# A change to a kernel

A Trainium2 kernel in raw Bass. Each change is traced through the code before it is run; then its result is given, and at the end why.

## The inputs

From the reference program:

~~~python
D_MODEL = 1024
BATCH = 1
SEQ = 512
DEPTH = 2
DEC_BATCH = 8
DEC_SEQ = 4
PAST_LEN = 4096
PAGE_SIZE = 128
HEAD_DIM = 64
SSD_WIDTH = D_MODEL // 2
SSD_HEADS = SSD_WIDTH // HEAD_DIM
SSD_HEAD_DIM = HEAD_DIM
SSD_GROUPS = 2
SSD_STATE = 128
SSD_CONV = 4
SSD_CONV_CH = SSD_WIDTH + 2 * SSD_GROUPS * SSD_STATE
SSD_CHUNK = 128
GLA_WIDTH = D_MODEL // 4
GLA_HEADS = GLA_WIDTH // HEAD_DIM
GLA_DV = HEAD_DIM
GLA_DK = HEAD_DIM // 2
GLA_GATE_RANK = 16
GLA_TAU = 16.0
GLA_CHUNK = 64
MLA_WIDTH = D_MODEL - SSD_WIDTH - GLA_WIDTH
MLA_HEADS = MLA_WIDTH // HEAD_DIM
MLA_NOPE = HEAD_DIM
MLA_ROPE = HEAD_DIM // 2
MLA_DV = HEAD_DIM
MLA_Q_LORA = 192
MLA_KV_LORA = 128
MLA_SCALE = (MLA_NOPE + MLA_ROPE) ** -0.5
ROPE_THETA = 10000.0
Q_BLOCK = 128
D_FF = 2816
FFN_CONV = 3
PLE_DIM = 256
DN_ALPHA = (2 * DEPTH) ** 0.25
DN_BETA = (8 * DEPTH) ** -0.25
IN_COLS = sum(IN_SPLITS)
kernel_name = "hymba_ssd_gla_mla_deepnorm_step"
~~~

The reference program's inputs, by name, type and shape:

~~~text
x_prompt: float32 [1, 512, 1024]
x_sample: float32 [8, 4, 1024]
cache_kv_latent: float32 [2, 320, 128, 128]
cache_k_rope: float32 [2, 320, 128, 32]
state_ssm: float32 [2, 8, 8, 64, 128]
state_ssm_conv: float32 [2, 8, 3, 1024]
state_gla: float32 [2, 8, 4, 32, 64]
state_ffn_conv: float32 [2, 8, 2, 2816]
page_table: int32 [8, 32]
p_prompt: float32 [2, 1, 512, 256]
p_sample: float32 [2, 8, 4, 256]
ln_in_g: float32 [1024]
ln_in_b: float32 [1024]
w_in: float32 [2, 1024, 2680]
ssd_conv_w: float32 [2, 4, 1024]
ssd_conv_b: float32 [2, 1024]
ssd_dt_bias: float32 [2, 8]
ssd_a_log: float32 [2, 8]
ssd_d: float32 [2, 8]
ssd_norm_g: float32 [2, 512]
gla_gate_w: float32 [2, 16, 128]
gla_gate_b: float32 [2, 128]
gla_norm_g: float32 [2, 64]
mla_q_norm_g: float32 [2, 192]
mla_w_uq: float32 [2, 192, 384]
mla_kv_norm_g: float32 [2, 128]
mla_w_uk: float32 [2, 128, 4, 64]
mla_w_uv: float32 [2, 128, 4, 64]
w_out: float32 [2, 1024, 1024]
ln1_g: float32 [2, 1024]
ln1_b: float32 [2, 1024]
ffn_w_up: float32 [2, 1024, 5632]
ffn_conv_w: float32 [2, 3, 2816]
ffn_conv_b: float32 [2, 2816]
ffn_w_down: float32 [2, 2816, 1024]
ple_w_proj: float32 [2, 256, 1024]
ple_w_gate: float32 [2, 1024, 1024]
ln2_g: float32 [2, 1024]
ln2_b: float32 [2, 1024]
~~~

## The kernel

This version passes the check below. Parts that the changes do not touch are left out, as marked.

~~~python
from contextlib import ExitStack
import concourse.bass as bass
from concourse import mybir
F32 = mybir.dt.float32
F32R = mybir.dt.float32r
I32 = mybir.dt.int32
U32 = mybir.dt.uint32
ALU = mybir.AluOpType
ACT = mybir.ActivationFunctionType
AX = mybir.AxisListType
P = 128
D = 1024
SEQ, NSEQ, LDEC = 512, 8, 4
DEPTH = 2
NS = NSEQ * LDEC
T = SEQ + NS
HALF = T // 2
KD = D // P
PT = SEQ // P
TT = PT + 1
# ... lines 21 to 27 left out
SCALE_MLA = (64 + 32) ** -0.5
ALPHA = (2 * DEPTH) ** 0.25
SH, SP_, SN = 8, 64, 128
# ... lines 31 to 38 left out
J_Z, J_Q, J_K, J_V, J_R, J_CQ, J_CKV, J_KR, J_KS, J_MISC = 0, 4, 5, 6, 8, 10, 11, 12, 13, 14
# ... lines 40 to 51 left out
CONST, NCONST = const_layout()
def host_constants():
    import numpy as np
    c = np.zeros((P, NCONST), np.float32)
    def put(name, a):
        lo, hi = CONST[name]
# ... lines 58 to 104 left out
def build(nc, a, o):
    pe, dve, act, pool = nc.tensor, nc.vector, nc.scalar, nc.gpsimd
    ctx = ExitStack()
    with ctx:
# ... lines 109 to 120 left out
        def sem(name):
            s = scopes[1].enter_context(nc.semaphore(name))
            this_stage.append(s)
            return s
# ... lines 125 to 137 left out
        proj = big[:, 0:15 * T].rearrange("p (j t) -> p j t", j=15)
# ... lines 139 to 143 left out
        mixT = sb("mixT", [P, KD, T])
        arena = sb("arena", [P, 2 * (RUN * R + RUN * RD)])
# ... lines 146 to 148 left out
        hst = sb("hst", [P, 512])
# ... lines 150 to 156 left out
        ps = ctx.enter_context(nc.psum_tensor("ps", [P, 8, 512], F32))
# ... lines 158 to 164 left out
        def C(name, rows=P):
            lo, hi = CONST[name]
            return cst[0:rows, lo:hi]
        ident = C("ident")
        sel = C("sel").rearrange("p (h m) -> p h m", h=4)
        def halves(bank, rows=P):
            return ps[0:rows, bank:bank + 2, 0:HALF]
        def two(ap):
            return ap.rearrange("p (h t) -> p h t", h=2)
        def col(k, row):
            return par[:, k, row:row + 1]
        W_CONV, B_CONV, G1, B1, G2, B2, ROW_A, ROW_B = 24, 28, 29, 30, 31, 32, 33, 34
# ... lines 177 to 185 left out
        def store(eng, dst, src):
            eng.dma_start(dst, src).then_inc(stored, 16)
            stores[0] += 16
        def start_load(eng, slot, pieces):
            for dst, src in pieces:
                eng.dma_start(dst, src).then_inc(ring_full[slot], 16)
# ... lines 192 to 251 left out
        def high_x(dst, src, s_high):
            for k in range(KD):
                act.activation(dst[:, k], src[:, k], ACT.Copy).then_inc(s_high, 1)
        def low_x(e, dst, src, high, s_high, s_low):
            for k in range(KD):
                e.wait_ge(s_high, k + 1)
                dve.tensor_tensor(dst[:, k], src[:, k], high[:, k].bitcast(F32), ALU.subtract).then_inc(s_low, 1)
# ... lines 259 to 268 left out
        def layer_norm(tag, gain, bias):
            new_stage()
            s_mean, s_ctr, s_sq, s_var, s_rstd, s_nrm, s_out = (
                sem(f"{tag}_{n}") for n in ("mean", "ctr", "sq", "var", "rstd", "nrm", "out"))
            sq = arena[:, 0:KD * T].rearrange("p (j t) -> p j t", j=KD)
            rstd = arena[:, KD * T:(KD + 1) * T]
            lv = arena[:, (KD + 1) * T:(KD + 2) * T]
            with nc.Block() as block:
# ... lines 277 to 290 left out
                def _(e):
                    e.wait_ge(s_mean, 1)
                    for k in range(KD):
                        dve.tensor_tensor(two(xT[:, k]), two(xT[:, k]), halves(0), ALU.subtract).then_inc(s_ctr, 1)
# ... lines 295 to 300 left out
                def _(e):
                    for k in range(KD):
                        e.wait_ge(s_ctr, k + 1)
                        act.activation(sq[:, k], xT[:, k], ACT.Square).then_inc(s_sq, 1)
                    e.wait_ge(s_var, 1)
                    act.activation(two(lv), halves(2), ACT.Ln, bias=C("eps_ln"))
                    e.drain()
                    act.activation(rstd, lv, ACT.Exp, scale=-0.5).then_inc(s_rstd, 1)
                    for k in range(KD):
                        e.wait_ge(s_nrm, k + 1)
                        act.activation(xT[:, k], xT[:, k], ACT.Identity, bias=bias(k)).then_inc(s_out, 1)
# ... lines 312 to 315 left out
        s_const, s_x, s_pg = sem("const_in"), sem("x_in"), sem("pages_in")
        s_tr, s_ev, s_idx = sem("x_transposed"), sem("x_kept"), sem("idx_ready")
        with nc.Block() as block:
# ... lines 319 to 324 left out
            def _(e):
# ... lines 326 to 335 left out
                e.wait_ge(s_tr, 2 * TT + 1)
                act.activation(lncol, ps[:, 6, 0:16].rearrange("p (k r) -> p k r", k=KD), ACT.Copy).then_inc(s_ev, 1)
                e.wait_ge(s_tr, 2 * TT + 2)
                act.activation(pagef[:, 32:40], ps[0:32, 7, 0:NSEQ], ACT.Copy).then_inc(s_ev, 1)
                e.wait_ge(s_ev, 2 * TT + 2)
            @block.tensor
            def _(e):
# ... lines 343 to 357 left out
                pe.transpose(ps[0:32, 7, 0:NSEQ], pagef[0:NSEQ, 0:32], ident[0:NSEQ, 0:NSEQ]).then_inc(s_tr, 1)
                e.wait_ge(s_ev, 2 * TT + 2)
                pe.matmul(ps[:, 7, 0:NSEQ], C("pgsel", 32), pagef[:, 32:40], start=True, stop=True).then_inc(s_tr, 1)
            @block.vector
            def _(e):
# ... lines 363 to 365 left out
                e.wait_ge(s_tr, 2 * TT + 3)
                dve.tensor_scalar(idx[:, :], ps[:, 7, 0:NSEQ], 4.0, C("quarter"), ALU.mult, ALU.add).then_inc(s_idx, 1)
# ... lines 368 to 376 left out
        dt_, la, cum, etot, wdt, tv, te = (sm(40 + 40 * i) for i in range(7))
# ... lines 378 to 383 left out
        with nc.Fori(0, DEPTH) as L:
            rows_a = mixT[:, :, :].rearrange("p j t -> p (j t)")[0:35, 0:D]
            s_rows, s_ptr, s_pev, s_w = sem("rows_in"), sem("par_transposed"), sem("par_kept"), sem("small_weights_in")
            with nc.Block() as block:
                @block.sync
                def _(e):
                    n = 0
                    for dst, src in [
# ... lines 392 to 407 left out
                        e.dma_start(dst, src, allow_slow_non_contiguous=True).then_inc(s_rows, 16)
# ... lines 409 to 413 left out
                def _(e):
# ... lines 415 to 434 left out
                    e.drain()
# ... lines 436 to 452 left out
            s_kept, s_cnv, s_xc = sem("proj_kept"), sem("conv_done"), sem("conv_silu")
            s_seed, s_rtr, s_rev = sem("conv_seeded"), sem("convrows_transposed"), sem("convrows_kept")
# ... lines 455 to 457 left out
            s_craw = sem("convrows_packed")
            s_wh, s_wl, s_xh, s_xl = (sem(f"in_{n}") for n in ("w_high", "w_low", "x_high", "x_low"))
            crow_s = arena[0:24, 3072:4096]
            with nc.Block() as block:
# ... lines 462 to 494 left out
                def _(e):
# ... lines 496 to 502 left out
                    for i, (t, c0, w, kind, j) in enumerate(PROJ_TILES):
# ... lines 504 to 513 left out
                        else:
                            dst = proj[0:w, j if kind != "z" else J_Z + j]
# ... lines 516 to 524 left out
                    e.drain()
# ... lines 526 to 541 left out
                def _(e):
                    low_x(e, xl_in, xT, xh_in, s_xh, s_xl)
                    dve.memset(F[:, :, 0:3], 0.0).then_inc(s_seed, 1)
                    for k in range(KD):
                        dve.tensor_copy(F[:, k, 3 + SEQ:].rearrange("p (b r) -> p b r", b=NSEQ)[:, :, 0:3],
                                        par[:, k, 0:24].rearrange("p (b r) -> p b r", b=NSEQ)).then_inc(s_seed, 1)
                    e.wait_ge(s_seed, 1 + KD)
                    for k in range(KD):
# ... lines 550 to 553 left out
                        dve.tensor_scalar(ac, F[:, k, 0:FO], col(k, W_CONV), col(k, B_CONV), ALU.mult, ALU.add)
                        for w in range(1, 4):
                            e.drain()
                            last = dve.scalar_tensor_tensor(out=ac, in0=F[:, k, w:w + FO], scalar=col(k, W_CONV + w),
                                                            in1=ac, op0=ALU.mult, op1=ALU.add)
                        last.then_inc(s_cnv, 1)
                    e.wait_ge(s_cnv, KD)
            new_stage()
            n_all = [(c * P, P) for c in range(PT)] + [(SEQ, NS)]
            s_dtt, s_dts, s_dte, s_cum, s_cumk = (sem(f"dt_{n}") for n in ("raw", "step", "exp", "cum", "kept"))
            s_tok, s_xw, s_bt, s_sc, s_ms, s_bc, s_dm, s_ec, s_e, s_se, s_cp, s_y, s_yev, s_u, s_hst = (
                sem(f"ssd_{n}") for n in ("tok", "xw", "bt", "scores", "masked", "cumrow", "diff", "expcum", "decay",
                                          "weighted", "cdecay", "y", "y_kept", "update", "state"))
# ... lines 567 to 579 stand in the diff
            st = Ff[:, 0:4096].rearrange("p (q n) -> p q n", q=32)
            finbuf = arena[:, 9728:10240]
            with nc.Block() as block:
                @block.sync
                def _(e):
                    for b in range(NSEQ):
                        e.dma_start(st[:, 4 * b:4 * b + 4, :],
                                    a["state_ssm"][L, b].rearrange("(g h) p n -> (h p) g n", h=2)).then_inc(s_stin, 16)
                    e.wait_ge(s_fink, 1)
                    store(e, o["ssm_prompt"][L, 0].rearrange("(g h) p n -> (h p) g n", h=2),
                          finbuf.rearrange("p (g n) -> p g n", g=4))
                    e.wait_ge(s_upk, 32)
# ... lines 592 to 594 left out
                def _(e):
                    for j, (t0, n) in enumerate(n_all):
                        last = pe.transpose(ps[0:n, 7, 32 * j:32 * j + 32], proj[M_DT:M_DT + 32, J_MISC, t0:t0 + n],
                                            ident[M_DT:M_DT + 32, M_DT:M_DT + 32])
                    last.then_inc(s_dtt, 1)
                    e.wait_ge(s_dts, 3)
                    la4 = la[:, 0:PT, :].rearrange("p j h -> p (j h)")
                    pe.matmul(ps[:, 7, 160:192], C("tri"), la4, start=True, stop=True)
                    pe.matmul(ps[:, 7, 192:224], C("ones"), la4, start=True, stop=True)
                    pe.matmul(ps[0:NS, 7, 224:232], C("trib", NS), la[0:NS, PT, :], start=True, stop=True)
# ... lines 605 to 611 stand in the diff
                            e.wait_ge(s_bt, c)
                        for k in range(4):
                            pe.transpose(ps[0:n, 0, k * P:(k + 1) * P], xc[:, k, cols], ident)
                        for k in range(2):
                            last = pe.transpose(ps[0:n, 1, k * P:(k + 1) * P], xc[:, 4 + k, cols], ident)
                        last.then_inc(s_tok, 1)
                        if c:
                            e.wait_ge(s_ms, c)
                        for g in range(2):
                            last = pe.matmul(ps[0:n, 2, g * n:(g + 1) * n], xc[:, 4 + g, cols], xc[:, 6 + g, cols],
                                             start=True, stop=True)
                        last.then_inc(s_sc, 1)
                        if c:
                            e.wait_ge(s_dm, c)
                            e.wait_ge(s_ec, c)
                        tri = C("tri") if n == P else C("trib", NS)
                        for h in range(SH):
# ... lines 629 to 634 stand in the diff
                        if c < PT:
# ... lines 636 to 647 stand in the diff
                        e.wait_ge(s_bt, c + 1)
# ... lines 649 to 665 stand in the diff
                            c0 = (h // 2) * NS + b * LDEC
# ... lines 667 to 703 stand in the diff
                    e.wait_ge(s_dtt, 1)
                    raw = ps[:, 7, 0:160].rearrange("p (j h) -> p j h", j=TT)
                    dve.tensor_tensor(tv[:, 0:PT, :], raw[:, 0:PT, 0:8], dtb.unsqueeze(1).to_broadcast([P, PT, 8]),
                                      ALU.add)
                    dve.tensor_tensor(tv[0:NS, PT, :], raw[0:NS, PT, 0:8], dtb[0:NS], ALU.add)
                    e.drain()
                    dve.scalar_tensor_tensor(out=te, in0=tv, scalar=-1.0, in1=tv, op0=ALU.mult, op1=ALU.max
                                             ).then_inc(s_dts, 1)
                    e.wait_ge(s_dte, 1)
                    dve.scalar_tensor_tensor(out=dt_, in0=tv, scalar=0.0, in1=te, op0=ALU.max, op1=ALU.add
                                             ).then_inc(s_dts, 1)
                    e.wait_ge(s_dts, 2)
                    dve.scalar_tensor_tensor(out=la, in0=dt_, scalar=-1.0,
                                             in1=aexp.unsqueeze(1).to_broadcast([P, TT, 8]),
                                             op0=ALU.mult, op1=ALU.mult).then_inc(s_dts, 1)
                    e.wait_ge(s_cum, 1)
                    for j, rows, src in [(slice(0, PT), P, slice(160, 192)), (slice(PT, TT), NS, slice(224, 232))]:
                        w = src.stop - src.start
                        dve.tensor_copy(cum[0:rows, j, :], ps[0:rows, 7, src].rearrange("p (j h) -> p j h", h=8))
                        dve.tensor_copy(etot[0:rows, j, :],
                                        ps[0:rows, 7, src.start + (32 if w == 32 else 8):
                                           src.stop + (32 if w == 32 else 8)].rearrange("p (j h) -> p j h", h=8))
                    e.drain()
                    dve.tensor_tensor(te, etot, cum, ALU.subtract).then_inc(s_cumk, 1)
# ... lines 728 to 747 stand in the diff
                        if c:
                            e.wait_ge(s_e, c)
                        for h in range(SH):
# ... lines 751 to 796 stand in the diff
                    act.activation(te, te, ACT.Exp, scale=-1.0)
                    e.drain()
                    act.activation(te, te, ACT.Ln, bias=1.0).then_inc(s_dte, 1)
                    e.wait_ge(s_cumk, 1)
                    act.activation(te, te, ACT.Exp).then_inc(s_cumk, 1)
                    act.activation(etot, etot, ACT.Exp).then_inc(s_cumk, 1)
# ... lines 803 to 811 stand in the diff
                        for g in range(2):
                            last = act.activation(EC[:, 4 * g:4 * g + 4],
                                                  ps[:, 3 + g, 0:4 * n].rearrange("p (h t) -> p h t", h=4), ACT.Exp)
                        last.then_inc(s_ec, 1)
# ... lines 816 to 854 stand in the diff
            s_lg, s_lu, s_ls, s_le, s_b, s_d, s_ex, s_q = (
                sem(f"gla_{n}") for n in ("logit", "logit_kept", "abs", "softplus", "cumsum", "rest", "exps", "qk"))
            s_gs, s_df, s_ge, s_pk, s_pr, s_at, s_ab, s_vt, s_vk, s_vm, s_gu, s_st, s_o, s_ok = (
                sem(f"glat_{n}") for n in ("state_in", "diff", "decay", "times_k", "times_q", "att", "att_spread",
                                           "tok", "tok_kept", "vmask", "update", "states", "out", "out_kept"))
            s_gq, s_gm, s_gr, s_gn = (sem(f"glan_{n}") for n in ("squared", "sumsq", "rstd", "normed"))
            gl, gb, geb, ged, gqs, gke = (arena[:, i * T:(i + 1) * T] for i in range(6))
            gqm = arena[:, 6 * T:10 * T].rearrange("p (h t) -> p h t", h=4)
            gp = [arena[:, 5440:7488], arena[:, 7488:9536]]
# ... lines 864 to 871 left out
            NCH = SEQ // GC
            b_tok, b_att, b_upd, b_out = (2, 6), (3, 7), (4, 0), (5, 1)
            gtiles = [(j * P, P, GC) for j in range(PT)] + [(SEQ, NS, LDEC)]
            with nc.Block() as block:
# ... lines 876 to 884 left out
                def _(e):
# ... lines 886 to 890 left out
                    def tokens(j):
                        t0, n, cw = gtiles[j]
# ... lines 893 to 896 left out
                        pe.transpose(ps[0:n, b_tok[j % 2], 256:384], gke[:, t0:t0 + n], ident).then_inc(s_vt, 1)
                    tokens(0)
                    for j, (t0, n, cw) in enumerate(gtiles):
                        nch, i2 = n // cw, j % 2
# ... lines 901 to 941 left out
                    sq = arena[:, 5440:5440 + 2 * T].rearrange("p (k t) -> p k t", k=2)
# ... lines 943 to 948 left out
                def _(e):
                    e.wait_ge(s_lg, 1)
                    act.activation(two(gl), halves(0), ACT.Identity, bias=par[:, 5, ROW_A:ROW_A + 1]).then_inc(s_lu, 1)
                    e.wait_ge(s_ls, 1)
                    act.activation(geb, ged, ACT.Exp, scale=-1.0)
                    e.drain()
                    act.activation(ged, geb, ACT.Ln, bias=1.0).then_inc(s_le, 1)
# ... lines 956 to 959 left out
                    act.activation(gat[:, NCH:NCH + NSEQ],
                                   gb[:, SEQ:T].rearrange("p (c i) -> p c i", i=LDEC)[:, :, LDEC - 1],
                                   ACT.Exp).then_inc(s_ex, 1)
                    e.wait_ge(s_d, 1)
                    act.activation(ged, ged, ACT.Exp).then_inc(s_ex, 1)
                    def decays(j):
                        t0, n, cw = gtiles[j]
                        e.wait_ge(s_df, j + 1)
                        act.activation(gp[j % 2][:, 0:n * cw], gp[j % 2][:, 0:n * cw], ACT.Exp).then_inc(s_ge, 1)
                    def tokens(j):
                        n, i2 = gtiles[j][1], j % 2
# ... lines 971 to 973 left out
                        act.activation(gvt[i2][0:n], ps[0:n, b_tok[i2], 0:256], ACT.Copy).then_inc(s_vk, 1)
                        act.activation(gkt[i2][0:n], ps[0:n, b_tok[i2], 256:384], ACT.Copy).then_inc(s_vk, 1)
# ... lines 976 to 989 left out
                    e.wait_ge(s_ok, TT)
                    e.wait_ge(s_at, TT)
                    act.activation(arena[:, 5440:5440 + 2 * T], mixT[:, 4:6, :].rearrange("p j t -> p (j t)"),
                                   ACT.Square).then_inc(s_gq, 1)
                    e.wait_ge(s_gm, 1)
                    rst = arena[:, 7488:7488 + 2 * T].rearrange("p (k t) -> p k t", k=2)
                    for k in range(2):
                        act.activation(two(rst[:, k]), halves(2 * k), ACT.Ln, bias=C("eps_rms"))
                    e.drain()
                    act.activation(rst, rst, ACT.Exp, scale=-0.5).then_inc(s_gr, 1)
                @block.vector
                def _(e):
# ... lines 1002 to 1006 left out
                    e.drain()
                    dve.tensor_scalar(gl, gl, 1.0 / 16.0, None, ALU.mult)
                    e.drain()
                    dve.tensor_tensor_scan(out=gb, data0=C("reset"), data1=gl, initial=0.0, op0=ALU.mult,
                                           op1=ALU.add).then_inc(s_b, 1)
# ... lines 1012 to 1018 left out
                    dve.tensor_scalar(gqs, proj[:, J_Q], 32 ** -0.5, None, ALU.mult).then_inc(s_q, 1)
# ... lines 1020 to 1022 left out
                    e.drain()
# ... lines 1024 to 1028 left out
                    dve.tensor_tensor(gke, proj[:, J_K], ged, ALU.mult).then_inc(s_q, 1)
                    def differences(j):
                        t0, n, cw = gtiles[j]
# ... lines 1032 to 1039 left out
                        e.drain()
                        dve.tensor_scalar(g, g, 0.0, None, ALU.min).then_inc(s_df, 1)
                    def times_queries(j):
                        t0, n, cw = gtiles[j]
# ... lines 1044 to 1049 left out
                    def states(j):
                        e.wait_ge(s_gu, j + 1)
                        u3 = ps[:, b_upd[j % 2], :].rearrange("p (c v) -> p c v", c=8)
                        if j < PT:
                            for c in range(8):
                                g = 8 * j + c
                                e.wait_ge(s_st, 1 + g)
                                dve.scalar_tensor_tensor(out=gS[:, g + 1, :], in0=gS[:, g, :],
                                                         scalar=gat[:, g:g + 1], in1=u3[:, c, :],
                                                         op0=ALU.mult, op1=ALU.add).then_inc(s_st, 1)
                        else:
# ... lines 1061 to 1064 left out
                            dve.tensor_tensor(gSn, gSn, u3, ALU.add).then_inc(s_st, 1)
                    def spread(j):
                        t0, n, cw = gtiles[j]
# ... lines 1068 to 1086 left out
                    rst = arena[:, 7488:7488 + 2 * T].rearrange("p (k t) -> p k t", k=2)
# ... lines 1088 to 1091 left out
                    e.drain()
# ... lines 1093 to 1096 left out
                def _(e):
                    def times_keys(j):
                        t0, n, cw = gtiles[j]
# ... lines 1100 to 1105 left out
                    def values_by_chunk(j):
                        n, i2 = gtiles[j][1], j % 2
# ... lines 1108 to 1111 left out
                        pool.tensor_tensor(gVm[i2][0:n], gvt[i2][0:n].unsqueeze(1).to_broadcast([n, 8, 256]),
                                           cm.unsqueeze(2).to_broadcast([n, 8, 256]), ALU.mult).then_inc(s_vm, 1)
# ... lines 1114 to 1121 left out
            s_mq, s_ms2, s_ml, s_mr, s_mn, s_qp, s_qk, s_kr, s_lq, s_lk, s_rq = (
                sem(f"mla_{n}") for n in ("squared", "sumsq", "ln", "rstd", "normed", "q_prod", "q_kept", "k_rope",
                                          "lat_prod", "lat_kept", "q_rope"))
            s_ct, s_ck, s_s, s_mk, s_mx, s_p, s_pn, s_pt, s_ptk, s_pv, s_ol, s_yo, s_yk = (
                sem(f"mlap_{n}") for n in ("tok", "tok_kept", "scores", "masked", "max", "exp", "probs", "probs_tr",
# ... lines 1127 to 1150 left out
            with nc.Block() as block:
# ... lines 1152 to 1164 left out
                def _(e):
# ... lines 1166 to 1196 left out
                    for j in range(TT):
                        n = P if j < PT else NS
                        dst = ps[0:n, 4, j * P:(j + 1) * P] if j < PT else ps[0:n, 5, 0:P]
# ... lines 1200 to 1241 left out
                def _(e):
# ... lines 1243 to 1264 left out
                    for i, (qt, h) in enumerate(steps):
# ... lines 1266 to 1269 left out
                        act.activation(Pp[:, i % 2, 0:nk], ps[:, i % 2, 0:nk], ACT.Exp, bias=stat[:, i, 1:2],
                                       scale=SCALE_MLA, accum_out=stat[:, i, 2:3]).then_inc(s_p, 1)
# ... lines 1272 to 1343 left out
            with nc.Block() as block:
# ... lines 1345 to 1353 left out
                def _(e):
# ... lines 1355 to 1372 left out
                    def scores(b):
                        sb_ = 4 - 3 * (b % 2)
                        for g in range(9):
# ... lines 1376 to 1391 left out
                            pe.matmul(ps[:, sb_, 64 * g1:64 * g1 + 64], krs[:, b % 2, g1, :],
                                      qbd[:, b].rearrange("p t q -> p (t q)"), start=(g1 == 0), stop=False,
                                      skip_group_check=True)
                            e.wait_ge(s_ttk, n + 1)
                            for q in range(4):
                                t = 4 * g1 + q
                                last = pe.matmul(ps[:, sb_, 16 * t:16 * t + 16], kvT[:, n % 4, q * P:(q + 1) * P],
                                                 qls[:, b].rearrange("p h l -> p (h l)"), start=False, stop=True,
                                                 skip_group_check=True)
# ... lines 1401 to 1491 left out
                def _(e):
# ... lines 1493 to 1519 left out
                    def normed(b):
                        e.wait_ge(s_zp, b + 1)
                        dve.reciprocal(rz, ps[0:16, 7, 0:1])
                        e.drain()
                        dve.tensor_scalar(olq[:, b, :], ps[0:16, 6, 0:R], rz, None, ALU.mult).then_inc(s_yl, 1)
# ... lines 1525 to 1595 left out
            with nc.Block() as block:
# ... lines 1597 to 1613 left out
                def _(e):
                    def transposed_rows():
                        e.wait_ge(s_pin, 32)
                        for j in range(TT):
                            n = P if j < PT else NS
                            for k in range(2):
                                dst = ps[:, k, j * P:j * P + n] if j < PT else ps[:, 2, k * NS:(k + 1) * NS]
# ... lines 1621 to 1947 left out
~~~

## The check

Each version is built for the chip and then run in the instruction-level simulator with its race detector on. The run must end, and the outputs must be finite and agree with the reference within bounds. A version can fail by a data race, a semaphore race, a deadlock, NaN or inf, wrong values, a read of memory that it has not written, or a refusal by the build. The simulator fills memory that was never written with NaN and refuses most reads of bytes that still belong to an earlier tile.

## Change 1, to the kernel above

~~~diff
--- before.py
+++ after.py
@@ -567,13 +567,20 @@
             s_stin, s_sttr, s_stk, s_bm, s_dc, s_dck, s_up, s_upk, s_fin, s_fink = (
                 sem(f"ssds_{n}") for n in ("state_in", "state_tr", "state_kept", "bmask", "dcol", "dcol_kept",
                                            "update", "updated", "final", "final_kept"))
-            s_dx = sem("ssds_decay_spread")
+            s_dx, s_stu = sem("ssds_decay_spread"), sem("ssds_state_used")
             s_zy, s_ysq, s_yms, s_yln, s_yrs, s_yn = (
                 sem(f"ssdn_{n}") for n in ("gated", "squared", "sumsq", "ln", "rstd", "normed"))
-            Xdt, wX, Btok = arena[:, 0:512], arena[:, 512:1024], arena[:, 1024:1280]
+            Xdt, wX, Btok = ([arena[:, lo:lo + w], arena[:, odd:odd + w]] for lo, odd, w in (
+                (0, 6656, 512), (512, 7168, 512), (1024, 7680, 256)))
             mS = arena[:, 1280:1536]
             def a8(lo, n):
                 return arena[:, lo:lo + 8 * n].rearrange("p (h t) -> p h t", h=SH)
+            SE_at, Cp_at = (4608, 7936), (5632, 8960)
+            gsq = arena[:, 3328:3328 + 4 * T].rearrange("p (j t) -> p j t", j=4)
+            grs = arena[:, 2176:2176 + 2 * T].rearrange("p (g t) -> p g t", g=2)
+            parts = [slice(0, SEQ), slice(SEQ, T)]
+            def sums(part, g):
+                return ps[:, (2, 6)[g], :] if part == 0 else ps[:, 7, 64 + g * NS:64 + (g + 1) * NS]
             hTs = arena[:, 6656:7680].rearrange("p (j m) -> p j m", j=2)
             Bm = arena[0:NS, 7680:9728].rearrange("p (b m) -> p b m", b=NSEQ)
             dcol = small[:, 320:352].rearrange("p (h b) -> p h b", h=4)
@@ -605,7 +612,8 @@
                     pe.matmul(ps[0:NS, 7, 232:240], C("blk", NS), la[0:NS, PT, :], start=True, stop=True).then_inc(
                         s_cum, 1)
                     e.wait_ge(s_cumk, 4)
-                    for c, (t0, n) in enumerate(n_all):
+                    def tokens_and_scores(c):
+                        t0, n = n_all[c]
                         cols = slice(t0, t0 + n)
                         if c:
                             e.wait_ge(s_xw, c)
@@ -629,6 +637,11 @@
                             last = pe.matmul(ps[:, 3 + h // 4, (h % 4) * n:(h % 4 + 1) * n],
                                              la[0:n, c, h:h + 1].to_broadcast([n, P]), tri, start=True, stop=True)
                         last.then_inc(s_bc, 1)
+                    tokens_and_scores(0)
+                    for c, (t0, n) in enumerate(n_all):
+                        i2 = c % 2
+                        if c < PT:
+                            tokens_and_scores(c + 1)
                         e.wait_ge(s_xw, c + 1)
                         e.wait_ge(s_se, c + 1)
                         e.wait_ge(s_cp, c + 1)
@@ -636,12 +649,12 @@
                             e.wait_ge(s_hst, c + 1)
                         if c:
                             e.wait_ge(s_yev, c)
-                        SE, Cp = a8(4608, n), a8(5632, n)
+                        SE, Cp = a8(SE_at[i2], n), a8(Cp_at[i2], n)
                         for h in range(SH):
                             q = 64 * (h % 2)
                             dst = ps[q:q + 64, 5, (h // 2) * n:(h // 2 + 1) * n]
-                            last = pe.matmul(dst, Xdt[0:n, 64 * h:64 * h + 64], SE[0:n, h], start=(c < PT or h < 2),
-                                             stop=False, skip_group_check=True)
+                            last = pe.matmul(dst, Xdt[i2][0:n, 64 * h:64 * h + 64], SE[0:n, h],
+                                             start=(c < PT or h < 2), stop=False, skip_group_check=True)
                             if c < PT:
                                 last = pe.matmul(dst, hst[:, 64 * h:64 * h + 64], Cp[:, h], start=False, stop=True,
                                                  skip_group_check=True)
@@ -649,17 +662,47 @@
                         if c < PT:
                             last.then_inc(s_y, 1)
                             for g in range(2):
-                                last = pe.matmul(ps[:, 6, g * 256:(g + 1) * 256], Btok[:, g * P:(g + 1) * P],
-                                                 wX[:, g * 256:(g + 1) * 256], start=True, stop=True)
+                                last = pe.matmul(ps[:, 6, g * 256:(g + 1) * 256], Btok[i2][:, g * P:(g + 1) * P],
+                                                 wX[i2][:, g * 256:(g + 1) * 256], start=True, stop=True)
                             last.then_inc(s_u, 1)
-                    Cp = a8(5632, NS)
-                    e.wait_ge(s_stin, 16 * NSEQ)
-                    for b in range(NSEQ):
+                    e.wait_ge(s_hst, PT + 1)
+                    for k in range(4):
+                        last = pe.transpose(ps[:, 6, k * P:(k + 1) * P], hst[:, k * P:(k + 1) * P], ident)
+                    last.then_inc(s_fin, 1)
+                    e.wait_ge(s_dx, 1)
+                    for g in range(4):
+                        last = pe.matmul(ps[:, 7, 8 * g:8 * g + 8],
+                                         arena[0:NS, 2560 + g * P:2560 + (g + 1) * P],
+                                         C("firstm", NS), start=True, stop=True)
+                    last.then_inc(s_dc, 1)
+                    def states_across(b):
                         if b >= 2:
                             e.wait_ge(s_stk, b - 1)
                         for k in range(4):
                             last = pe.transpose(ps[:, 3 + b % 2, k * P:(k + 1) * P], st[:, 4 * b + k, :], ident)
                         last.then_inc(s_sttr, 1)
+                    def update(i):
+                        bh, g = i // 4, i % 4
+                        if i >= 2:
+                            e.wait_ge(s_upk, 4 * (i - 1))
+                        pe.matmul(ps[:, i % 2, :].rearrange("p (b n) -> p b n", b=4), wX[0][0:NS, g * P:(g + 1) * P],
+                                  Bm[:, 4 * bh:4 * bh + 4, (g // 2) * P:(g // 2 + 1) * P],
+                                  start=True, stop=True).then_inc(s_up, 1)
+                    def sums_of_squares(part):
+                        for g in range(2):
+                            for k in range(2):
+                                last = pe.matmul(sums(part, g), C("ones"), gsq[:, 2 * g + k, parts[part]],
+                                                 start=(k == 0), stop=(k == 1))
+                        last.then_inc(s_yms, 1)
+                    Cp = a8(Cp_at[0], NS)
+                    e.wait_ge(s_stin, 16 * NSEQ)
+                    states_across(0)
+                    e.wait_ge(s_bm, 1)
+                    for b in range(NSEQ):
+                        if b + 1 < NSEQ:
+                            states_across(b + 1)
+                        if b >= 4:
+                            update(b - 4)
                         e.wait_ge(s_stk, b + 1)
                         for h in range(SH):
                             q = 64 * (h % 2)
@@ -667,37 +710,18 @@
                             last = pe.matmul(ps[q:q + 64, 5, c0:c0 + LDEC],
                                              hTs[:, b % 2, 64 * h:64 * h + 64], Cp[:, h, b * LDEC:(b + 1) * LDEC],
                                              start=False, stop=True, skip_group_check=True)
-                    last.then_inc(s_y, 1)
-                    e.wait_ge(s_hst, PT + 1)
-                    for k in range(4):
-                        last = pe.transpose(ps[:, 0, k * P:(k + 1) * P], hst[:, k * P:(k + 1) * P], ident)
-                    last.then_inc(s_fin, 1)
-                    e.wait_ge(s_dx, 1)
-                    for g in range(4):
-                        last = pe.matmul(ps[:, 7, 8 * g:8 * g + 8],
-                                         arena[0:NS, 2560 + g * P:2560 + (g + 1) * P],
-                                         C("firstm", NS), start=True, stop=True)
-                    last.then_inc(s_dc, 1)
-                    e.wait_ge(s_bm, 1)
-                    for i in range(8):
-                        g, bh = i // 2, i % 2
-                        if i < 2:
-                            e.wait_ge(s_stk, NSEQ)
-                        else:
-                            e.wait_ge(s_upk, 4 * (i - 1))
-                        pe.matmul(ps[:, 3 + i % 2, :].rearrange("p (b n) -> p b n", b=4),
-                                  wX[0:NS, g * P:(g + 1) * P],
-                                  Bm[:, 4 * bh:4 * bh + 4, (g // 2) * P:(g // 2 + 1) * P],
-                                  start=True, stop=True).then_inc(s_up, 1)
-                    sq = arena[:, 0:4 * T].rearrange("p (j t) -> p j t", j=4)
-                    e.wait_ge(s_ysq, 1)
-                    for g in range(2):
-                        for h in range(2):
-                            for k in range(2):
-                                last = pe.matmul(ps[:, 2 * g + h, 0:HALF], C("ones"),
-                                                 sq[:, 2 * g + k, h * HALF:(h + 1) * HALF],
-                                                 start=(k == 0), stop=(k == 1))
-                    last.then_inc(s_yms, 1)
+                        last.then_inc(s_stu if b < NSEQ - 1 else s_y, 1)
+                        if b == 3:
+                            e.wait_ge(s_fink, 1)
+                            e.wait_ge(s_ysq, 1)
+                            sums_of_squares(0)
+                    update(4)
+                    update(5)
+                    e.wait_ge(s_dck, 1)
+                    e.wait_ge(s_ysq, 2)
+                    sums_of_squares(1)
+                    update(6)
+                    update(7)
                 @block.vector
                 def _(e):
                     dve.memset(hst[:, :], 0.0).then_inc(s_hst, 1)
@@ -728,20 +752,23 @@
                     e.wait_ge(s_cumk, 3)
                     dve.tensor_tensor(wdt, te, dt_, ALU.mult).then_inc(s_cumk, 1)
                     e.wait_ge(s_cumk, 4)
-                    for c, (t0, n) in enumerate(n_all):
-                        cols = slice(t0, t0 + n)
-                        dm, E, SE = a8(1536, n), a8(2560, n), a8(4608, n)
+                    def weighted_tokens(c):
+                        t0, n = n_all[c]
+                        i2 = c % 2
+                        dm = a8(1536, n)
                         e.wait_ge(s_tok, c + 1)
-                        if c:
-                            e.wait_ge(s_u, c)
+                        if c >= 2:
+                            e.wait_ge(s_u, c - 1)
                         x3 = ps[0:n, 0, :].rearrange("p (h d) -> p h d", h=SH)
-                        for dst, w in ((Xdt, dt_), (wX, wdt)):
+                        for dst, w in ((Xdt[i2], dt_), (wX[i2], wdt)):
                             last = dve.tensor_tensor(dst[0:n].rearrange("p (h d) -> p h d", h=SH), x3,
                                                      w[0:n, c, :].unsqueeze(2).to_broadcast([n, SH, 64]), ALU.mult)
                         last.then_inc(s_xw, 1)
                         e.wait_ge(s_sc, c + 1)
                         mask = (C("tri") if n == P else C("trib", NS)).unsqueeze(1).to_broadcast([n, 2, n])
                         m3 = mS[0:n, 0:2 * n].rearrange("p (g t) -> p g t", g=2)
+                        if c:
+                            e.wait_ge(s_se, c)
                         dve.tensor_tensor(m3, ps[0:n, 2, 0:2 * n].rearrange("p (g t) -> p g t", g=2), mask, ALU.mult
                                           ).then_inc(s_ms, 1)
                         e.wait_ge(s_bc, c + 1)
@@ -751,46 +778,71 @@
                             last = dve.tensor_scalar(dm[0:n, h], ps[0:n, 3 + h // 4, (h % 4) * n:(h % 4 + 1) * n],
                                                      cum[0:n, c, h:h + 1], 0.0, ALU.subtract, ALU.min)
                         last.then_inc(s_dm, 1)
+                    def decayed_scores(c):
+                        n = n_all[c][1]
+                        E, SE = a8(2560, n), a8(SE_at[c % 2], n)
+                        m3 = mS[0:n, 0:2 * n].rearrange("p (g t) -> p g t", g=2)
                         e.wait_ge(s_e, c + 1)
                         e.wait_ge(s_ms, c + 1)
+                        if c >= 2:
+                            e.wait_ge(s_y, c - 1)
                         for g in range(2):
                             last = dve.tensor_tensor(SE[0:n, 4 * g:4 * g + 4], E[0:n, 4 * g:4 * g + 4],
                                                      m3[:, g].unsqueeze(1).to_broadcast([n, 4, n]), ALU.mult)
                         last.then_inc(s_se, 1)
+                    def output(c):
+                        t0, n = n_all[c]
+                        cols = slice(t0, t0 + n)
                         e.wait_ge(s_y, c + 1)
                         for k in range(4):
                             last = dve.scalar_tensor_tensor(out=mixT[:, k, cols], in0=xc[:, k, cols],
                                                             scalar=col(k, ROW_B), in1=ps[:, 5, k * n:(k + 1) * n],
                                                             op0=ALU.mult, op1=ALU.add)
                         last.then_inc(s_yev, 1)
-                        if c < PT:
-                            h3 = hst[:, :].rearrange("p (h d) -> p h d", h=SH)
-                            dve.tensor_tensor(h3, h3, etot[:, c, :].unsqueeze(2).to_broadcast([P, SH, 64]), ALU.mult)
-                            e.wait_ge(s_u, c + 1)
-                            e.drain()
-                            dve.tensor_tensor(hst[:, :], hst[:, :], ps[:, 6, :], ALU.add).then_inc(s_hst, 1)
+                    def gated(part):
+                        e.wait_ge(s_yev, (PT, TT)[part])
+                        dve.tensor_tensor(mixT[:, 0:4, parts[part]], mixT[:, 0:4, parts[part]],
+                                          proj[:, J_Z:J_Z + 4, parts[part]], ALU.mult).then_inc(s_zy, 1)
+                    def normed(part):
+                        e.wait_ge(s_yrs, part + 1)
+                        for k in range(4):
+                            dve.scalar_tensor_tensor(out=mixT[:, k, parts[part]], in0=mixT[:, k, parts[part]],
+                                                     scalar=col(k, ROW_A), in1=grs[:, k // 2, parts[part]],
+                                                     op0=ALU.mult, op1=ALU.mult).then_inc(s_yn, 1)
+                    h3 = hst[:, :].rearrange("p (h d) -> p h d", h=SH)
+                    weighted_tokens(0)
+                    decayed_scores(0)
+                    for c in range(PT):
+                        weighted_tokens(c + 1)
+                        output(c)
+                        dve.tensor_tensor(h3, h3, etot[:, c, :].unsqueeze(2).to_broadcast([P, SH, 64]), ALU.mult)
+                        e.wait_ge(s_u, c + 1)
+                        e.drain()
+                        dve.tensor_tensor(hst[:, :], hst[:, :], ps[:, 6, :], ALU.add).then_inc(s_hst, 1)
+                        decayed_scores(c + 1)
                     dve.tensor_copy(arena[0:NS, 2560:3072].rearrange("p (h d) -> p h d", h=SH),
                                     etot[0:NS, PT, :].unsqueeze(2).to_broadcast([NS, SH, 64])).then_inc(s_dx, 1)
+                    gated(0)
                     e.wait_ge(s_dck, 1)
-                    for i in range(8):
-                        g, bh = i // 2, i % 2
+                    def updated(i):
+                        bh, g = i // 4, i % 4
                         e.wait_ge(s_up, i + 1)
+                        if i % 4 == 0:
+                            e.wait_ge(s_sttr, 4 * (bh + 1))
                         for q in range(4):
                             b = 4 * bh + q
                             dve.scalar_tensor_tensor(out=st[:, 4 * b + g, :], in0=st[:, 4 * b + g, :],
-                                                     scalar=dcol[:, g, b:b + 1],
-                                                     in1=ps[:, 3 + i % 2, q * P:(q + 1) * P],
+                                                     scalar=dcol[:, g, b:b + 1], in1=ps[:, i % 2, q * P:(q + 1) * P],
                                                      op0=ALU.mult, op1=ALU.add).then_inc(s_upk, 1)
-                    e.wait_ge(s_yev, TT)
-                    dve.tensor_tensor(mixT[:, 0:4, :], mixT[:, 0:4, :], proj[:, J_Z:J_Z + 4, :], ALU.mult
-                                      ).then_inc(s_zy, 1)
-                    e.wait_ge(s_yrs, 1)
-                    rst = arena[:, 4 * T:6 * T].rearrange("p (g t) -> p g t", g=2)
-                    for k in range(4):
-                        dve.scalar_tensor_tensor(out=mixT[:, k, :], in0=mixT[:, k, :], scalar=col(k, ROW_A),
-                                                 in1=rst[:, k // 2, :], op0=ALU.mult, op1=ALU.mult
-                                                 ).then_inc(s_yn, 1)
-                    e.wait_ge(s_yn, 4)
+                    for i in range(4):
+                        updated(i)
+                    output(PT)
+                    gated(1)
+                    normed(0)
+                    for i in range(4, 8):
+                        updated(i)
+                    normed(1)
+                    e.wait_ge(s_yn, 8)
                 @block.scalar
                 def _(e):
                     e.wait_ge(s_dts, 1)
@@ -803,9 +855,9 @@
                     for c, (t0, n) in enumerate(n_all):
                         dm, E, EC = a8(1536, n), a8(2560, n), a8(3584, n)
                         e.wait_ge(s_tok, c + 1)
-                        if c:
-                            e.wait_ge(s_u, c)
-                        act.activation(Btok[0:n], ps[0:n, 1, 0:256], ACT.Copy).then_inc(s_bt, 1)
+                        if c >= 2:
+                            e.wait_ge(s_u, c - 1)
+                        act.activation(Btok[c % 2][0:n], ps[0:n, 1, 0:256], ACT.Copy).then_inc(s_bt, 1)
                         e.wait_ge(s_dm, c + 1)
                         if c:
                             e.wait_ge(s_cp, c)
@@ -816,39 +868,49 @@
                         if c:
                             e.wait_ge(s_se, c)
                         act.activation(E[0:n], dm[0:n], ACT.Exp).then_inc(s_e, 1)
-                    for b in range(NSEQ):
-                        e.wait_ge(s_sttr, b + 1)
-                        act.activation(hTs[:, b % 2, :], ps[:, 3 + b % 2, :], ACT.Copy).then_inc(s_stk, 1)
                     e.wait_ge(s_fin, 1)
-                    act.activation(finbuf, ps[:, 0, :], ACT.Copy
-                                   ).then_inc(s_fink, 1)
+                    act.activation(finbuf, ps[:, 6, :], ACT.Copy).then_inc(s_fink, 1)
                     e.wait_ge(s_dc, 1)
                     act.activation(dcol, ps[:, 7, 0:32].rearrange("p (g b) -> p g b", g=4), ACT.Copy
                                    ).then_inc(s_dck, 1)
-                    e.wait_ge(s_zy, 1)
-                    e.wait_ge(s_up, 8)
-                    sq = arena[:, 0:4 * T]
-                    act.activation(sq, mixT[:, 0:4, :].rearrange("p j t -> p (j t)"), ACT.Square).then_inc(s_ysq, 1)
-                    e.wait_ge(s_yms, 1)
-                    rst = arena[:, 4 * T:6 * T].rearrange("p (g t) -> p g t", g=2)
-                    for g in range(2):
-                        act.activation(two(rst[:, g, :]), halves(2 * g), ACT.Ln, bias=C("eps_rms"), scale=1.0 / 256)
-                    e.drain()
-                    act.activation(rst, rst, ACT.Exp, scale=-0.5).then_inc(s_yrs, 1)
+                    def squares(part):
+                        e.wait_ge(s_zy, part + 1)
+                        act.activation(gsq[:, :, parts[part]], mixT[:, 0:4, parts[part]], ACT.Square
+                                       ).then_inc(s_ysq, 1)
+                    def factors(part):
+                        e.wait_ge(s_yms, part + 1)
+                        for g in range(2):
+                            act.activation(grs[:, g, parts[part]], sums(part, g), ACT.Ln, bias=C("eps_rms"),
+                                           scale=1.0 / 256)
+                        e.drain()
+                        act.activation(grs[:, :, parts[part]], grs[:, :, parts[part]], ACT.Exp, scale=-0.5
+                                       ).then_inc(s_yrs, 1)
+                    for b in range(NSEQ):
+                        e.wait_ge(s_sttr, b + 1)
+                        if b >= 2:
+                            e.wait_ge(s_stu, b - 1)
+                        act.activation(hTs[:, b % 2, :], ps[:, 3 + b % 2, :], ACT.Copy).then_inc(s_stk, 1)
+                        if b == 0:
+                            squares(0)
+                        if b == 6:
+                            factors(0)
+                    squares(1)
+                    factors(1)
                 @block.gpsimd
                 def _(e):
                     for c, (t0, n) in enumerate(n_all):
-                        EC, Cp = a8(3584, n), a8(5632, n)
+                        EC, Cp = a8(3584, n), a8(Cp_at[c % 2], n)
                         e.wait_ge(s_ec, c + 1)
-                        if c:
-                            e.wait_ge(s_y, c)
+                        if c >= 2:
+                            e.wait_ge(s_y, c - 1)
                         for g in range(2):
                             last = pool.tensor_tensor(Cp[:, 4 * g:4 * g + 4], EC[:, 4 * g:4 * g + 4],
                                                       xc[:, 6 + g, t0:t0 + n].unsqueeze(1).to_broadcast([P, 4, n]),
                                                       ALU.mult)
                         last.then_inc(s_cp, 1)
                     e.wait_ge(s_bt, TT)
-                    pool.tensor_tensor(Bm, Btok[0:NS].unsqueeze(1).to_broadcast([NS, NSEQ, 256]),
+                    e.wait_ge(s_u, PT)
+                    pool.tensor_tensor(Bm, Btok[0][0:NS].unsqueeze(1).to_broadcast([NS, NSEQ, 256]),
                                        C("seqm", NS).unsqueeze(2).to_broadcast([NS, NSEQ, 256]), ALU.mult
                                        ).then_inc(s_bm, 1)
             new_stage()
~~~

### Trace

1. Hunks in order.
- H1: adds `s_stu`. Doubles `Xdt`, `wX`, `Btok` (odd copies at arena 6656:7168, 7168:7680, 7680:7936). Adds `SE_at` (4608, 7936), `Cp_at` (5632, 8960), `gsq` 3328:5504, `grs` 2176:3264, and `sums` in banks 2, 6 and 7 (columns 64:128).
- H2, H3: PE's `tokens_and_scores(c+1)` is issued ahead of the y matmuls of chunk c.
- H4, H5: parity indices. The final transpose moves to bank 6 and, with the dcol matmuls, ahead of the state loop. `update` goes to banks 0/1. `s_stu` is raised per b.
- H6, H7: DVE is split into functions with waits on `s_u`, `s_se`, `s_y`, `s_sttr`. The norm runs in two parts.
- H8, H9: ACT and Pool waits are loosened by one chunk. `s_stu` wait added; `s_u >= PT` added before `Bm`.

2. Space. The odd `Cp` ends at 8960+1024 = 9984, below `finbuf`'s end at 10240, but it overlaps `finbuf` 9728:10240. It also overlaps `Bm` 7680:9728. `hTs` 6656:7680 overlaps the odd `Xdt` and `wX`. Each overlap is tested below.

3. Progress of the chunk loop. PE `tokens_and_scores(1)` needs `s_xw`, `s_bt`, `s_ms`, `s_dm`, `s_ec` at 1, and all follow from tokens(0). PE y(0) needs `s_se >= 1`, raised in `decayed_scores(0)`, which precedes `weighted_tokens(1)`.
At c=2, `weighted_tokens(2)` needs `s_u >= 1` (PE iteration 0) and `s_tok >= 3` (start of iteration 1). It comes after `decayed_scores(1)`, so y(1) has `s_se >= 2`. ACT c=2 needs `s_cp >= 2`; Pool c=1 needs only `s_ec >= 2`.
At the last trip, y(4) needs `s_yev >= 4` and `s_se >= 5`, both from DVE trip c=3. No cycle in this loop.

4. Double buffers. `Xdt[i2]`, `wX[i2]` and `Btok[i2]` of chunk c overwrite those of c-2, and `s_u >= c-1` is raised by the update matmul of c-2, after its y matmuls. The Trainium skill, TensorE: Matmul & The Clock Gate, states that matmuls end in program order, so that increment covers both. `SE` and `Cp` wait `s_y >= c-1`, raised by y(c-2). `mS` is rewritten after `s_se >= c`. `dm` keeps `s_e >= c`, and `E` keeps `s_se >= c`. All four close.

5. Loop banks. Bank 6 update(c) follows the `s_hst >= c+1` wait, raised by the add that read update(c-1). Bank 5 y(c) waits `s_yev >= c`. Banks 3/4 for chunk c wait `s_dm`, `s_ec >= c`. In the other direction, ACT reads banks 3/4 after `s_dm >= c+1`, so never beside DVE.

6. Final transpose into bank 6. It waits `s_hst >= 5`, the last DVE read of bank 6. ACT writes `finbuf` after `s_fin`, whose transposes follow y(3), the last reader of odd `Cp`. Pool's write of that `Cp` precedes y(3) through `s_cp >= 4`.

7. dcol. DVE copies into arena 2560:3072, which is `E`, right after `decayed_scores(4)` read it on the same engine. The Trainium skill, VectorE: DVE Perf Modes, warns about same-engine read-after-write. This is a write after a read on an in-order queue, so no stale value is read. ACT's write of `E`(4) was awaited through `s_e >= 5`. Bank 7 columns 0:32 are rewritten long after `s_cumk >= 4`.

8. `Bm`. Does Pool overwrite live odd buffers? It waits `s_u >= 4`, which follows y(3) and update(3), the last readers of `Btok[1]`, odd `SE` and odd `Cp`. It reads `Btok[0]` of chunk 4 after `s_bt >= 5`. The writers of the odd buffers are ordered before y(3), so the chain is complete.

9. `hTs`. ACT's copy b waits `s_sttr >= b+1`, issued after update(3), so the odd `Xdt`/`wX` are dead. Slot reuse: b=2 waits `s_stu >= 1`, raised by matmuls b=0; b=7 waits 6, raised by b=5. `s_stu` totals 7. Banks 3/4: `states_across(0)` follows PE's waits `s_se >= 5` and `s_cp >= 5`, which imply `s_dm` and `s_ec` at 5. `states_across(b)` waits `s_stk >= b-1`, the copy out of the same bank.

10. `update(i)` in bank i%2. Bank 0's last reader is covered by `s_xw >= 5`, bank 1's by `s_bt >= 5` through `s_bm`. Reuse at i=2 waits `s_upk >= 4`, i=7 waits 24, the end of `updated(5)`. The new index `bh, g = i // 4, i % 4` matches on both engines. `updated(0)` writes `st` of sequences 0..3 after `s_sttr >= 4`, and `updated(4)` those of 4..7 after 8. `s_upk` still totals 32.

11. Tail progress. PE at b=3 needs `s_ysq >= 1`: ACT `squares(0)` after b=0 needs `s_zy >= 1` from `gated(0)`, which needs only `s_yev >= 4`. PE b=6 `update(2)` needs `updated(0)`, which needs `s_dck`, `s_up >= 1`: both earlier. ACT `factors(0)` after b=6 needs `s_yms >= 1`, raised at b=3. After b=7, `s_y` = 5 releases `output(4)`, `gated(1)`, `squares(1)`. `update(5)` needs `s_upk >= 16`, before `output(4)`. `sums_of_squares(1)` needs `s_ysq >= 2`, which depends on nothing later on PE. `updated(6)` needs `update(6)`, which needs only `updated(4)`. No wait is left unmet.

12. `gsq` 3328:5504 covers `EC` (3584:4608) and even `SE` (4608 on). Is `squares(0)` ordered after their readers? It follows ACT's wait `s_sttr >= 1`. That increment comes after y(4), the reader of `SE`(4), and after PE's `s_cp >= 5`, which covers Pool's read of `EC`. Even `Cp` at 5632 and `wX[0]` at 512 stay outside `gsq`.

13. `grs` 2176:3264 covers `dm`'s tail, `E`, and the spread at 2560:3072. `factors(0)` waits `s_yms >= 1`, after the dcol matmuls that read the spread, which waited on `s_dx`. Part 1 occupies 2688:2720 and 3232:3264, disjoint from the part 0 columns that `normed(0)` reads.

14. Sum banks. Part 0 writes bank 2 (last reader covered by `s_se >= 5`) and bank 6 after `s_fink >= 1`; each is [128, 512], one bank. Part 1 writes bank 7 after `s_dck >= 1`. Its two groups share a bank. The Trainium skill, PSUM — Partial Sum Buffer, warns that a second first-flagged matmul clears the bank's bits; group g=0 is finished before g=1 starts, and data stays. Bank 5 receives no first-flagged write between y(4) and the state matmuls.

15. `mixT` parts. `squares(0)` reads columns 0:512 while `output(4)` writes 512:544, disjoint bytes. `normed(0)` writes after `s_yrs >= 1`, downstream of `squares(0)`. `gated(1)` waits `s_yev >= 5`. Every counted semaphore has a single raising engine in order. Lines 592 to 594 of the sync engine are left out.

16. Weighing. No certain fault was found. The riskiest new access is `squares(0)` writing `gsq` over even `SE` and `EC`, closed by ACT's `e.wait_ge(s_sttr, b + 1)` behind PE's `s_cp` wait and y(4). Next is `Bm`, closed by `e.wait_ge(s_u, PT)`. The version is expected to pass.

Verdict before the run: it passes the check (chance of passing: 80 in 100).

### Result

The version failed with a data race.

~~~text
RaceCondition: Single-core race (core 0)
WRITE(arena) without proper synchronization with prior op READ(arena) which is DVE instruction #169, but this WRITE is only synchronized with DVE instructions through #167.
Prior Instruction I-2713 : DVE TensorTensor wait:S[ssd_y]>=3 out=[dt.float32@arena_set+4608:[[10240, 32], [1, 128]]] in=[dt.float32@arena_set+2560:[[10240, 32], [1, 128]], dt.float32@arena_set+1280:[[10240, 32], [0, 4], [1, 32]]] op=AluOpType.mult 
Current Instruction I-2715 : DVE TensorCopy out=[dt.float32@arena_set+2560:[[10240, 32], [1, 512]]] in=[dt.float32@small_set+192:[[400, 32], [1, 8], [0, 64]]]  update:S[ssds_decay_spread]++1
~~~

## Trying a fix

Both instructions are DVE's. The prior one, #169, is the g=1 multiply of `decayed_scores(4)`: it reads `E` at arena 2560 and writes even `SE` at 4608, behind `s_y >= 3`. The current one copies `etot` into `arena[0:NS, 2560:3072]` and raises `s_dx`. No wait or drain stands between them, so only #167 and earlier are known finished. Step 7 saw the overlap but took queue order as enough. Before the change, `output(4)` and its `s_y >= 5` wait stood ahead of the copy, behind PE's `s_se >= 5`; moving `output(PT)` below `updated(3)` removed that order. A repair can await the multiplies. Waiting for `s_se >= TT` does so without restoring the late `output`. The other printed DVE reuses (`mS`, `dm`, `SE`, `hst`) have completion waits.

~~~diff
--- before.py
+++ after.py
@@ -821,4 +821,5 @@
                         dve.tensor_tensor(hst[:, :], hst[:, :], ps[:, 6, :], ALU.add).then_inc(s_hst, 1)
                         decayed_scores(c + 1)
+                    e.wait_ge(s_se, TT)
                     dve.tensor_copy(arena[0:NS, 2560:3072].rearrange("p (h d) -> p h d", h=SH),
                                     etot[0:NS, PT, :].unsqueeze(2).to_broadcast([NS, SH, 64])).then_inc(s_dx, 1)
~~~

The last multiply of `decayed_scores(4)` raises `s_se` to 5, and that increment precedes the new wait on the same queue, so the copy starts after both reads of `E` and no deadlock arises. No count or space total changes. The remaining risk is a second race that this one hid, chiefly in the split norm, where `gsq` and `grs` reuse dead buffers and two parts interleave. Their chains close when recounted, so passing is likely. Chance of passing: 82 in 100.

The patched version passed the check.

The run confirms that the added wait removes the race; the patched version was not run on a chip. It cures the fault and gives up only the chance that the copy starts before the last multiplies end. The cause names "the g=1 multiply": the message's reads at 2560 and 1280 and write at 4608 are g=0, since g=1 would write from 4736. The wait covers both.

## Why change 1 failed

The race report supplies the rule: for two DVE compute instructions, a write over bytes that the earlier one reads has to be ordered after that read's completion, and issue order does not count. Before the change, `e.wait_ge(s_y, c + 1)` at c = 4 did that. The Trainium skill, VectorE: DVE Perf Modes, measures stale same-engine reads after writes; harm from this write after a read on a chip is open.

The trace in hindsight. Step 7 found the exact pair and dismissed it: "This is a write after a read on an in-order queue, so no stale value is read." It took queue order for completion order.

The printed code gave two warnings. The same diff adds `if c: e.wait_ge(s_se, c)` before the DVE rewrites `mS`, whose earlier reader is also the DVE. Step 4 used that wait to close `mS`, and step 7 did not ask why the copy over `E` had none. Listing the waits that left with the moved `output(PT)` would also have exposed the gap. Step 16 then omitted the copy from the risks.

Step 15's "Every counted semaphore has a single raising engine" is false: both DVE and ACT raise `s_cumk`, in unchanged lines. The patched version passed with that left as it was. Step 1 labels the hunks up to H9, but the diff has ten: the per-b raise of `s_stu` is in the sixth, the DVE functions are in the seventh and eighth, and the ACT and Pool changes are in the ninth and tenth. This had no part in the failure.

To carry over. When a raw Bass change reorders work on one engine, check each unchanged write to reused scratch for the wait that used to order it after the last reader of those bytes. Between two DVE compute instructions the reader also needs a semaphore wait or a drain before the overwrite, since the race detector does not accept issue order there.
